# A change to a kernel

A Trainium2 kernel in raw Bass. Each change is traced through the code before it is run; then its result is given, and at the end why.

## The inputs

From the reference program:

~~~python
D_MODEL = 2048
BATCH = 1
SEQ = 256
DEPTH = 1
MEM_LEN = 256
RWKV_HEADS = 16
RWKV_HEAD_DIM = 64
RWKV_WIDTH = RWKV_HEADS * RWKV_HEAD_DIM
ATT_Q_HEADS = 16
ATT_KV_HEADS = 4
ATT_HEAD_DIM = 64
ATT_WIDTH = ATT_Q_HEADS * ATT_HEAD_DIM
ATT_KV_WIDTH = ATT_KV_HEADS * ATT_HEAD_DIM
MIX_WIDTH = RWKV_WIDTH + ATT_WIDTH
WINDOW = 128
BLOCK = 128
DECAY_RANK = 96
ICLR_RANK = 96
VRES_RANK = 64
GATE_RANK = 256
GN_EPS = 64e-5
RWKV_COLS = 3 * RWKV_WIDTH + 2 * DECAY_RANK + 2 * ICLR_RANK + GATE_RANK
IN_COLS = RWKV_COLS + ATT_WIDTH + 2 * ATT_KV_WIDTH
N_BUCKETS = 32
MAX_DISTANCE = 128
XATT_HEADS = 4
XATT_HEAD_DIM = 128
XATT_WIDTH = XATT_HEADS * XATT_HEAD_DIM
N_GROUPS = 4
EXPERTS_PER_GROUP = 8
TOP_K = 2
D_EXPERT = 512
EPS = 1e-6
NEG_INF = -1e30
kernel_name = "hymba_rwkv7_swa_hmoe_encoder"
~~~

The reference program's inputs, by name, type and shape:

~~~text
x: float32 [1, 256, 2048]
mem: float32 [1, 256, 2048]
w_in: float32 [1, 2048, 5248]
shift_prev: float32 [1, 3712]
shift_next: float32 [1, 3712]
decay_w0: float32 [1, 2, 1024]
decay_w2: float32 [1, 2, 96, 1024]
iclr_a0: float32 [1, 2, 1024]
iclr_a2: float32 [1, 2, 96, 1024]
gate_w2: float32 [1, 256, 1024]
vres_v0: float32 [0, 1024]
vres_w1: float32 [0, 1024, 64]
vres_w2: float32 [0, 64, 1024]
k_k: float32 [1, 1024]
k_a: float32 [1, 1024]
r_k: float32 [1, 1024]
ln_x_gain: float32 [1, 1024]
ln_x_bias: float32 [1, 1024]
att_sink: float32 [1, 16]
att_out_gain: float32 [1, 1024]
rel_bias_table: float32 [32, 16]
w_out: float32 [1, 2048, 2048]
norm_mix: float32 [1, 2048]
norm_xatt: float32 [1, 2048]
mem_norm: float32 [1, 2048]
xatt_wq: float32 [1, 2048, 512]
xatt_wk: float32 [1, 2048, 512]
xatt_wv: float32 [1, 2048, 512]
xatt_wo: float32 [1, 512, 2048]
norm_moe: float32 [1, 2048]
router_coarse_w: float32 [1, 2048, 4]
router_coarse_b: float32 [1, 4]
router_fine_w: float32 [1, 2048, 32]
router_fine_b: float32 [1, 4, 8]
expert_w_gate: float32 [1, 4, 8, 2048, 512]
expert_w_up: float32 [1, 4, 8, 2048, 512]
expert_w_down: float32 [1, 4, 8, 512, 2048]
final_norm: float32 [2048]
~~~

## The kernel

This version passes the check below. Parts that the changes do not touch are left out, as marked.

~~~python
import math
from contextlib import ExitStack
import numpy as np
import concourse.bass as bass
from concourse import mybir
F32 = mybir.dt.float32
I32 = mybir.dt.int32
ALU = mybir.AluOpType
ACT = mybir.ActivationFunctionType
AX = mybir.AxisListType
ds = bass.ds
P = 128
D, T, TB = 2048, 256, 2
# ... lines 14 to 22 left out
NE, NG, EPG, F = 32, 4, 8, 512
# ... lines 24 to 29 left out
ID, BO, MK, SM, SU, ON, IO, TV, LT, HB, TH, IC = 0, 128, 256, 512, 768, 896, 1024, 1088, 1092, 1156, 1157, 1161
# ... lines 31 to 71 left out
        self.before = self.base + self.n
# ... lines 73 to 80 left out
def encoder(nc, a, out):
    with ExitStack() as ctx:
        def sb(name, shape, dt=F32):
            return ctx.enter_context(nc.sbuf_tensor(name, shape, dt))
        def sem(name):
            return ctx.enter_context(nc.semaphore(name))
        ring = sb("ring", [P, 3, SLOT])
        wide = sb("wide", [P, SLOT])
        hnT = wide[:, 0:SLOT // 2].rearrange("p (c t) -> p c t", t=T)
        tokA = sb("tokA", [P, TB, D])
        rest = sb("rest", [P, 40 * T])
        rkv = rest[:, 0:24 * T].rearrange("p (c t) -> p c t", t=T)
        aa = rest[:, 24 * T:40 * T].rearrange("p (z c t) -> p z c t", z=2, t=T)
        sw = wide[:, SLOT // 2:SLOT].rearrange("p (z c t) -> p z c t", z=2, t=T)
        gg = sb("gg", [P, CT, T])
        tmp = sb("tmp", [P, 2064])
        cst = sb("cst_sb", [P, NCST])
        prm = sb("prm", [P, 208])
        dprm = sb("dprm", [P, 40])
        st = sb("st", [P, 64])
        exps = sb("exps", [P, 32])
        warm = sb("warm", [P, 1])[:]
        ps = ctx.enter_context(nc.psum_tensor("ps", [P, 8, 512], F32))
        ident = cst[:, ID:ID + P]
        tokB = sw[:].rearrange("p z c t -> p z (c t)")
        ringf = ring[:].rearrange("p s n -> p (s n)")
        tokAf = tokA[:].rearrange("p b d -> p (b d)")
        rkvf = rest[:, 0:24 * T]
        def slot_k(s, n=F):
            return ring[:, s, 0:KD * n].rearrange("p (k n) -> p k n", n=n)
        def slot_d(s):
            return ring[:, s, :].rearrange("p (k n) -> p k n", n=D)
        dw2 = rkvf[0:DR, 0:2048].rearrange("p (z c) -> p z c", z=2)
        aw2 = rkvf[0:DR, 2048:4096].rearrange("p (z c) -> p z c", z=2)
        gw2 = rkvf[:, 4096:6144].rearrange("p (k c) -> p k c", k=2)
# ... lines 116 to 122 stand in the diff
        late = ring[:, 2, :]
        bias = late[:, 0:4 * BAND].rearrange("p (i e j) -> p i e j", i=2, e=2)
        prob = late[:, 1536:2560].rearrange("p (i e j) -> p i e j", i=2, e=2)
        probT = late[:, 2560:3584].rearrange("p (i e b q) -> p i e b q", i=2, e=2, b=2)
        yaT = hnT[:, CT:KD, :]
        Vtok = hnT[:, 0:CT, :].rearrange("p c t -> p (c t)").rearrange("p (b n) -> p b n", b=2)
        relw = late[0:AH, 3584:4096]
        bucket = late[0:32, 4096:4608]
        band = late[0:AH, 4608:5120]
        relT = late[0:32, 5120:5136]
        negm = late[:, 5136:5168].rearrange("p (b h) -> p b h", b=2)
        den = late[:, 5168:5200].rearrange("p (b h) -> p b h", b=2)
        skt = late[:, 5200:5232].rearrange("p (b h) -> p b h", b=2)
        sinkb = late[:, 5232:5248]
        yajunk = late[:, 0:2048].rearrange("p (b c) -> p b c", b=2)
        ya = late[:, 5632:7680].rearrange("p (b c) -> p b c", b=2)
        sht_late = late[:, 7680:8192].rearrange("p (i t) -> p i t", t=T)
        early = ring[:, 1, :]
        GG = early[:, 0:2048].rearrange("p (g e i m t) -> p g e i m t", g=4, e=2, i=2, m=2)
        GB, GK = GG[:, :, :, 0], GG[:, :, :, 1]
        XB = early[:, 2048:3072].rearrange("p (g e n) -> p g e n", g=4, e=2)
        X = early[:, 3072:4096].rearrange("p (g m e n) -> p g m e n", g=4, m=2, e=2)
        PRN = [early[:, o:o + 1536].rearrange("p (g e k n) -> p g e k n", g=4, e=2, k=3) for o in (4096, 5632)]
        TT = early[:, 7168:7424].rearrange("p (g n) -> p g n", g=4)
        AR = late[:, 0:1024].rearrange("p (z m t) -> p z m t", z=2, m=2)
        BT = late[:, 1024:1536].rearrange("p (z t) -> p z t", z=2)
        KT = late[:, 1536:2048].rearrange("p (z t) -> p z t", z=2)
        BKh = late[:, 2048:3072].rearrange("p (m z t) -> p m z t", m=2, z=2)
        NB = late[:, 3072:4608].rearrange("p (g n) -> p g n", g=4)
        SS = late[:, 5120:5376].rearrange("p (z i n) -> p z i n", z=2, i=2)
        RH = late[:, 7680:8192].rearrange("p (g t) -> p g t", g=4)
        nrm_ = tmp[:, 0:5 * T].rearrange("p (i t) -> p i t", t=T)
        Yp, DEV, VAR, DSQ, BNS = (nrm_[:, i] for i in range(5))
        ew = tokAf[:, 0:4096].rearrange("p (i t) -> p i t", t=T)
        (KKR, SQ, CS0, CS1, Q0, Q1, QA, E_R0, E_B0, E_A0, E_R1, E_B1, E_A1, KD0, KD1, BON) = range(16)
# ... lines 158 to 216 left out
        gathered h_out landed_b up_rest dn_lo dn_hi out_done zeroed prm_tr prm_ok dve_chain dve_chain2 act_chain
        sq_done var_done std_done rw_nrm rw_vare rw_std hn_done hn_tr hn_ev_a hn_ev_v tile_mm tile_ev tile_sh lora_act
        lora_mm lora_ev v_tr v_ev rel_mm rel_ok sc_mm sc_sum sc_max pr_done pt_tr pt_ev o_mm ya_done ya_sq ya_hn
# ... lines 220 to 224 left out
        S = {n: sem(n) for n in names}
        PLACE = (ring[:, 2, :], ring[:, 0, :], rest[:, 0:SLOT], ring[:, 1, :])
# ... lines 227 to 234 left out
        def rows(eng, part, done="par_in"):
# ... lines 236 to 244 left out
            eng.wait_ge(S["zeroed"], 1)
# ... lines 246 to 248 left out
        def _(sp):
# ... lines 250 to 253 left out
            for n in range(19):
                s = where[n]
                src, w = stream[n]
                dst = slot_d(s) if w == D else slot_k(s, w)
# ... lines 258 to 266 left out
                if n in (3, 4):
                    for j in range(4):
                        d = dst[:, :, P * j:P * j + P].rearrange("p k (e n) -> p k e n", e=2)
# ... lines 270 to 272 left out
                else:
                    sp.dma_start(dst, src).then_inc(landed[s], 16)
            def gate_up(m, name, e):
                sp.dma_start(PLACE[m % 4], a[name][ds(e, 1)].rearrange("o (p k) n -> p (o k n)", p=P)).then_inc(PLACE_SEM[m % 4], 16)
            def down(m, e):
                dst = PLACE[m % 4].rearrange("p (h x) -> p h x", h=2)
                src = a["wd"][ds(e, 1)].rearrange("o (h p c) n -> p (o h) (c n)", h=2, p=P)
                sp.dma_start(dst, src).then_inc(PLACE_SEM[m % 4], 16)
# ... lines 281 to 284 left out
            def quad(q, j0, begins=False, ends=False):
                for r in range(4):
# ... lines 287 to 294 left out
                    elif ends and r == 3:
                        for h, done in ((0, PLACE_SEM[2]), (1, S["up_rest"])):
                            c = slice(SLOT // 2 * h, SLOT // 2 * h + SLOT // 2)
# ... lines 298 to 301 left out
                    if ends and r == 3:
                        last = a["wd"][NE - 1].rearrange("(h p c) n -> p h c n", h=2, p=P)
                        for n, h, done in ((0, 0, PLACE_SEM[3]), (0, 1, S["dn_lo"]), (1, 0, S["dn_hi"]), (1, 1, S["dn_hi"])):
                            c = slice(D // 2 * n, D // 2 * n + D // 2)
# ... lines 306 to 314 left out
            for q in range(4):
                dst = PLACE[3].rearrange("p (k q n) -> p k q n", q=4, n=F)[:, :, q]
                src = a["wg"][1].rearrange("(p k q) n -> p k q n", p=P, q=4)[:, :, q]
                sp.wait_ge(S["xw_mm"], 2 * q + 2)
                sp.dma_start(dst, src).then_inc(S["gate_rest"] if q < 3 else PLACE_SEM[3], 16)
# ... lines 320 to 328 left out
            for part, k0, k1 in ((1, 0, 4), (2, 4, 8), (3, 8, KD - KA)):
                c = slice(F * k0, F * k1)
# ... lines 331 to 337 left out
                    sp.wait_ge(S["m_up"], 2)
                sp.dma_start(in_d(1)[:, k, :], rows_[:, k // 2, k % 2, :]).then_inc(S["dn_lo"] if k < 3 else PLACE_SEM[1], 16)
            for n in range(2):
                c = slice(D // 2 * n, D // 2 * n + D // 2)
                src = a["wg"][2].rearrange("(p k r) n -> p k (r n)", p=P, r=D // F)
                sp.wait_ge(S["m_dn"], 2 + n)
                sp.dma_start(in_d(2)[:, :, c], src[:, :, c]).then_inc(S["gate_rest"] if n == 0 else PLACE_SEM[2], 16)
            sp.wait_ge(S["m_gate"], 3)
            gate_up(7, "wu", 2)
            sp.wait_ge(S["m_up"], 3)
            down(8, 2)
            sp.wait_ge(S["m_dn"], 5)
            gate_up(9, "wg", 3)
            sp.wait_ge(S["m_gate"], 4)
            gate_up(10, "wu", 3)
            sp.wait_ge(S["m_up"], 4)
            down(11, 3)
            with sp.Fori(1, NE // 4 - 1) as q:
                quad(q, 4 * q)
            quad(NE // 4 - 1, NE - 4, ends=True)
            with sp.If(blocks > 1):
                with sp.Fori(1, blocks) as b:
                    quad(0, b * NE, begins=True)
                    with sp.Fori(1, NE // 4 - 1) as q:
                        quad(q, b * NE + 4 * q)
                    quad(NE // 4 - 1, b * NE + (NE - 4), ends=True)
            ov = out.rearrange("(b p) d -> p b d", p=P)
            for b in range(TB):
                for n, done in ((0, "fin_a"), (1, "fin_o")):
                    q = slice(D // 2 * n, D // 2 * n + D // 2)
                    sp.wait_ge(S[done], 2 * b + 2)
                    sp.dma_start(ov[:, b, q], tokA[:, b, q]).then_inc(S["out_done"], 16)
            sp.wait_ge(S["out_done"], 16 * 4)
        @block.gpsimd
        def _(pool):
            pool.memset(warm, 1.0)
            pool.memset(praw[:, :, :], 0.0).then_inc(S["zeroed"], 1)
            pool.memset(raw[:, :, 0:1], 0.0)
# ... lines 376 to 383 stand in the diff
            pool.dma_start(sinkb, bass.AP(tensor=a["att_sink"].tensor, offset=0, ap=[[0, P], [1, AH]])).then_inc(S["rel_in"], 16)
            pool.wait_ge(S["rel_ok"], 1)
            pool.dma_start(wrel.ap(), relw).then_inc(S["wrel_out"], 16)
            pool.wait_ge(S["wrel_out"], 16)
            for jq in range(8):
                if jq >= 2:
                    pool.wait_ge(S["sc_sum"], 2 * jq - 2)
                toep = bass.AP(tensor=wrel, offset=512 * (8 * (jq // 4) + jq % 4), ap=[[1, P], [4 * 512, 2], [1, BAND]])
                pool.dma_start(bias[:, jq % 2], toep).then_inc(S[f"bias_in{jq % 2}"], 16)
            pool.wait_ge(S["ya_done"], 18)
            pool.wait_ge(S["ya_sq"], 3)
            pool.memset(late[:, 3072:5632], 0.0).then_inc(S["zeroed"], 1)
            eye = cst[:, IC:IC + CH].unsqueeze(1).broadcast_to([P, 2, CH])
            for n in range(4 * CT):
                pool.wait_ge(S["rw_mask"], n + 1)
                pool.tensor_tensor(PRN[1][:, n % 4, :, 1, :], GB[:, n % 4, :, 0, :], eye, ALU.add).then_inc(S["rw_r1"], 1)
            pool.wait_ge(S["rw_tte"], 4 * CT)
            pool.dma_start(tokA[:], a["x"].rearrange("(b p) d -> p b d", p=P)).then_inc(S["x2_in"], 16)
            pool.dma_start(memtok, a["mem"].rearrange("(b p) d -> p b d", p=P)).then_inc(S["mem_in"], 16)
            pool.wait_ge(S["hn_tr"], 16)
            pool.dma_start(gain_fin, bass.AP(tensor=a["final_norm"].tensor, offset=0, ap=[[0, P], [1, D]])).then_inc(S["gain_in"], 16)
            pool.dma_start(wr[:, :, 0:NG], a["wc"].rearrange("(k p) n -> p k n", p=P)).then_inc(S["route_in"], 16)
            pool.dma_start(wr[:, :, NG:NR], a["wf"].rearrange("(k p) n -> p k n", p=P)).then_inc(S["route_in"], 16)
            pool.dma_start(gain_moe, a["norm_moe"].rearrange("(p k) -> p k", p=P)).then_inc(S["route_in"], 16)
            pool.dma_start(rb[:, 0:NG], bass.AP(tensor=a["bc"].tensor, offset=0, ap=[[0, P], [1, NG]])).then_inc(S["route_in"], 16)
            pool.dma_start(rb[:, NG:NR], bass.AP(tensor=a["bf"].tensor, offset=0, ap=[[0, P], [1, NE]])).then_inc(S["route_in"], 16)
            for n in range(8):
                q, b = n // 2, n % 2
                pool.wait_ge(S["xw_add"], n + 1)
                pool.tensor_copy(tokB[:, b, :].rearrange("p (k q) -> p k q", k=KD)[:, :, 32 * q:32 * q + 32],
# ... lines 414 to 420 stand in the diff
                                        bounds_check=T - 1, oob_is_err=False).then_inc(S["gathered"], 16)
            pool.wait_ge(S["r_cnt"], 1)
            pool.wait_ge(S["m_tr"], 1)
            gather()
            pool.wait_ge(S["r_cntv"], 1)
            blocks = pool.value_load(nblk[0:1, 0:1], min_val=1, max_val=T // CAP)
            with pool.Fori(0, blocks) as b:
                with pool.Fori(0, NE // 2) as d:
                    duo = b * (NE // 2) + d
                    pool.wait_ge(S["gathered"], 16 * duo + 16)
                    pool.sem_inc(S["pool_step"], 1)
                    pool.wait_ge(S["r_cnt"], duo + 2)
                    pool.wait_ge(S["m_tr"], 4 * duo + 5)
                    pool.sem_inc(S["pool_step"], 1)
                    gather()
            pool.wait_ge(S["gathered"], blocks * (8 * NE) + 16)
        def stat(n, k):
            return st[:, n * 6 + 2 * k:n * 6 + 2 * k + 2]
        LORA_BANKS = ((2, 3, 4), (5, 6, 7))
        NORMS = [(tokA, tokB, tokB, hnT, P_MIX), (memtok, tokB, memtok, memT, P_MEM),
                 (tokA, tokB, tokB, hnT, P_XATT)]
        S_BANK = (4, 0)
        WO_BANK, TR_BANK = (0, 1, 2, 3, 4, 5, 0, 1), (0, 1, 2, 3, 4, 5, 2, 3)
        @block.scalar
        def _(act):
            ac = Chain(act, S["act_chain"])
            A = nc.scalar.activation
            act.dma_start(cst[:], a["cst"]).then_inc(S["cst_in"], 16)
            rows(act, 0)
            A(warm, warm, ACT.Sqrt)
            def squares(n, ready, value):
                src, junk = NORMS[n][0], NORMS[n][1]
                act.wait_ge(ready, value)
                for b in range(TB):
                    A(junk[:, b, :], src[:, b, :], ACT.Square, accum_out=stat(n, 0)[:, b:b + 1]).then_inc(S["sq_done"], 1)
            def std(n, turn_):
                act.wait_ge(S["var_done"], turn_)
                A(stat(n, 2), stat(n, 1), ACT.Sqrt).then_inc(S["std_done"], 1)
            def turned(n):
                dst, g = NORMS[n][3], NORMS[n][4]
                for k in range(2, KD, 4):
                    act.wait_ge(S["hn_tr"], KD // 2 * n + k // 2 + 1)
                    for c in (k, k + 1):
                        src = ps[:, k // 2, T * (c % 2):T * (c % 2) + T]
                        ins = A(dst[:, c, :], src, ACT.Copy, scale=prm[:, g + c:g + c + 1])
                    ins.then_inc(S["hn_ev_a"], 1)
            for b in range(TB):
                act.wait_ge(S[f"x_in{b}"], 16)
                A(tokB[:, b, :], tokA[:, b, :], ACT.Square, accum_out=stat(0, 0)[:, b:b + 1]).then_inc(S["sq_done"], 1)
                act.wait_ge(S["first_var"], b + 1)
                A(stat(0, 2)[:, b:b + 1], stat(0, 1)[:, b:b + 1], ACT.Sqrt).then_inc(S["first_std"], 1)
            act.wait_ge(S["prm_ok"], 1)
            turned(0)
            def tile_raw(m, n, rows_):
                act.wait_ge(S["tile_mm"], m + 1)
                if n >= 2:
                    act.wait_ge(S["tile_sh"], n - 1)
                A(raw[0:rows_, n % 2, 1:T + 1], ps[0:rows_, m % 2, 0:T], ACT.Copy).then_inc(S["tile_ev"], 1)
            def lora_out(c):
                act.wait_ge(S["lora_mm"], c + 1)
                b0, b1, b2 = LORA_BANKS[c % 2]
                for z in range(2):
                    A(sw[:, z, c, :], ps[:, b0, T * z:T * z + T], ACT.Sigmoid, bias=prm[:, P_W0 + 8 * z + c:P_W0 + 8 * z + c + 1])
                    A(aa[:, z, c, :], ps[:, b1, T * z:T * z + T], ACT.Sigmoid, bias=prm[:, P_A0 + 8 * z + c:P_A0 + 8 * z + c + 1])
                A(gg[:, c, :], ps[:, b2, 0:T], ACT.Copy).then_inc(S["lora_ev"], 1)
            act.wait_ge(S["zeroed"], 2)
            for m in range(6):
                tile_raw(m, m, DR if m < 4 else P)
# ... lines 489 to 501 stand in the diff
                    A(qT[:, m - 10, :], src, ACT.Copy).then_inc(S["tile_ev"], 1)
                if m > 10:
                    lora_out(m - 11)
            lora_out(CT - 1)
            def pt_out(i):
# ... lines 507 to 513 stand in the diff
                for e in range(2):
                    h = 8 * (jq // 4) + jq % 4 + 4 * e
                    ins = A(prob[:, i % 2, e, :], prob[:, i % 2, e, :], ACT.Exp, bias=negm[:, qb, h:h + 1],
                            accum_out=den[:, qb, h:h + 1])
                ins.then_inc(S["pr_done"], 1)
            gam = exps[:, 0:8]
            def exponential(p, n, now=False):
                if n == 0:
                    act.wait_ge(S["rw_q"], p + 1)
                if n == 3 and not now:
                    act.wait_ge(S["rw_gnow"], p)
                if n == 4 and not now:
                    act.wait_ge(S["rw_prep"], p)
                if n in (3, 7):
                    q = slice(0, 3) if n == 3 else slice(5, 8)
                    A(gam[:, q], exps[:, 16:19] if n == 3 else exps[:, 28:31], ACT.Exp, scale=-C0).then_inc(S["rw_exp"], 1)
                elif n < 8:
                    to, of, sign = ((E_R0, Q0, -1), (E_B0, Q0, 1), (E_A0, QA, -1), None, (E_R1, Q1, -1), (E_B1, Q1, 1), (E_A1, CS1, 1))[n]
                    A(ew[:, to], ew[:, of], ACT.Exp, scale=sign * C0)
            def key_norm(p):
                act.wait_ge(S["rw_n2e"], p + 1)
                A(ew[:, SQ], ew[:, SQ], ACT.Sqrt).then_inc(S["rw_nrm"], 1)
            def head_std(p):
                act.wait_ge(S["rw_vare"], p + 1)
                A(VAR, VAR, ACT.Sqrt).then_inc(S["rw_std"], 1)
            for j in range(24):
                tile_raw(18 + j, 6 + j, P)
                if 1 <= j <= 16:
                    pt_out(j - 1)
                if j < 16:
                    exp_scores(j)
                if j == 17:
                    act.wait_ge(S["sc_sum"], 17)
                    A(skt, skt, ACT.Exp).then_inc(S["ya_sq"], 1)
                if j == 18:
                    act.wait_ge(S["ya_done"], 18)
                    for b in range(TB):
                        A(yajunk[:, b, :], ya[:, b, :], ACT.Square, accum_out=stat(4, 0)[:, b:b + 1]).then_inc(S["ya_sq"], 1)
                if j == 20:
                    for n in range(8):
                        exponential(0, n, now=True)
                    std(4, 1)
                if j == 21:
                    key_norm(0)
            for c in range(CT):
                act.wait_ge(S["ya_tr"], c // 2 * 2 + 2)
                A(yaT[:, c, :], ps[:, 2 + c // 2, T * (c % 2):T * (c % 2) + T], ACT.Copy,
# ... lines 561 to 567 stand in the diff
                    A(warm, warm, ACT.Sqrt)
                for g in range(4):
                    act.wait_ge(S["rw_x0"], 4 * p + g + 1)
                    A(XB[:, g], ps[:, 2 * g:2 * g + 2, 0:P], ACT.Copy)
                    A(NB[:, g], ps[:, 2 * g, P:F], ACT.Copy).then_inc(S["rw_x0ev"], 1)
                for n in range(24):
                    l, g = n // 4, n % 4
                    if n == 7:
                        continue
                    act.wait_ge(S["rw_pt"], 24 * p + n + 1)
                    k = (slice(0, 3, 2), slice(0, 3), slice(0, 3), slice(0, 3), slice(1, 3), slice(1, 2))[l]
                    got = ps[:, 2 * g:2 * g + 2, 0:3 * CH].rearrange("p e (k n) -> p e k n", k=3)
                    A(PRN[(l + 1) % 2][:, g, :, k], got[:, :, k], ACT.Copy).then_inc(S["rw_pte"], 1)
                    if n == 9:
                        if not first:
                            head_std(p - 1)
                        if not last:
                            key_norm(p + 1)
                for g in range(4):
                    act.wait_ge(S["rw_xf"], 4 * p + g + 1)
                    A(X[:, g].rearrange("p m e n -> p e m n"), ps[:, 2 * g:2 * g + 2, 0:P].rearrange("p e (m n) -> p e m n", m=2),
                      ACT.Copy).then_inc(S["rw_xe"], 1)
                if next_:
                    A(warm, warm, ACT.Exp)
                    act.wait_ge(S["rw_tte"], 4 * p + 1)
                    for n in range(3):
                        exponential(p + 2, n)
                for i in range(3):
                    for z in range(2):
                        act.wait_ge(S["rw_s"], 6 * p + 2 * i + z + 1)
                        A(SS[:, z, i % 2, :], ps[:, S_BANK[i % 2] + 2 * z, T:T + CH], ACT.Copy).then_inc(S["rw_se"], 1)
                if next_:
                    for n in range(3, 8):
                        exponential(p + 2, n)
            pair_(0, True, False, True)
            with act.Fori(0, CT - 3) as i:
# ... lines 604 to 612 left out
            for f in range(4):
                act.wait_ge(S["xk_mm"], f + 1)
                A(kxT[:, f, :], ps[:, f, 0:T], ACT.Copy).then_inc(S["xk_ev"], 1)
            for b in range(TB):
                act.wait_ge(S["xk_mm"], 5 + b)
                A(vx[:, b, :], ps[:, 4 + b, :], ACT.Copy).then_inc(S["xk_ev"], 1)
            turned(2)
            def queries(f):
                act.wait_ge(S["xk_mm"], 7 + f)
                A(qxT[:, f, :], ps[:, f % 2, 0:T], ACT.Copy).then_inc(S["xk_ev"], 1)
            def exp_head(h):
                act.wait_ge(S["xs_max"], h + 1)
                for b in range(TB):
                    k = 2 * h + b
                    A(xp[:, h, b, :], ps[:, 2 + h % 2, T * b:T * b + T], ACT.Exp, bias=exps[:, 8 + k:9 + k], scale=XD ** -0.5,
                      accum_out=exps[:, 16 + k:17 + k]).then_inc(S["xs_exp"], 1)
            def head_turned(h):
                act.wait_ge(S["xs_tr"], h + 1)
                A(xpT[:, h].rearrange("p b t -> p (b t)"), ps[:, 4 + h % 2, :], ACT.Copy).then_inc(S["xs_trev"], 1)
            def head_out(h):
                act.wait_ge(S["xo_mm"], h + 1)
                A(oT[:, h, :], ps[:, 6 + h % 2, 0:T], ACT.Copy).then_inc(S["xo_ev"], 1)
# ... lines 635 to 652 left out
            def rows_turned(n, c0=0):
# ... lines 654 to 656 left out
                A(hnT[:, k:k + 4 - c0, P * b:P * b + P], src, ACT.Copy).then_inc(S["r_ev"], 1)
# ... lines 658 to 675 left out
            with act.Fori(0, blocks) as b:
# ... lines 677 to 679 left out
                def table(d):
                    duo = b * (NE // 2) + d
                    act.wait_ge(S["r_tab"], duo + 1)
                    for e in range(2):
                        for h in range(2):
                            ins = A(tab[CAP * h:CAP * h + CAP, ds(2 * d + e, 1)].rearrange("p o v -> p (o v)"),
                                    ps[CAP * e:CAP * e + CAP, 6, 3 * e:3 * e + 3], ACT.Copy)
                    ins.then_inc(S["r_tabok"], 1)
                def turned_rows(j, duo):
                    act.wait_ge(S["r_oht"], duo + 1)
                    act.wait_ge(S["comb"], 4 * j + 4)
                    for e in range(2):
                        for h in range(2):
                            ins = A(OHT[CAP * h:CAP * h + CAP, e], ps[CAP * e:CAP * e + CAP, 7, 0:T], ACT.Copy)
                    ins.then_inc(S["r_ohtok"], 1)
                def job(d, i, first=False, last=False):
# ... lines 696 to 709 left out
                    A(ysb[:, 0:F], ps[:, 4, :], ACT.Copy).then_inc(S["m_ya"], 1)
                    if last:
# ... lines 712 to 717 left out
                        A(ysb[:, F:2 * F], ps[:, 5, :], ACT.Copy).then_inc(S["m_yv"], 1)
# ... lines 719 to 738 left out
            for t in range(TB):
                for h in range(2):
                    A(fin_part(t, h, 0), gained[:, t, F * h:F * h + F], ACT.Copy, scale=stat(5, 2)[:, t:t + 1]).then_inc(S["fin_a"], 1)
        @block.vector
        def _(dve):
# ... lines 744 to 750 left out
            def normed(n):
                src, _, dst, _, _ = NORMS[n]
                dve.wait_ge(S["sq_done"], 2 * n + 2)
                rstd(n, D, EPS, n + 1)
                for b in range(TB):
                    ins = V.tensor_scalar(dst[:, b, :], src[:, b, :], stat(n, 2)[:, b:b + 1], None, ALU.mult)
                    if b == 0:
                        dc.add(ins)
                    else:
                        ins.then_inc(S["hn_done"], 1)
            vals = rt[:, 516:708].rearrange("p (b e v) -> p b e v", b=2, e=NE)
            def block_rstd(n, b, turn_):
                one = slice(b, b + 1)
# ... lines 764 to 766 left out
            def turned(n):
                dst, g = NORMS[n][3], NORMS[n][4]
                for k in range(0, KD, 4):
                    dve.wait_ge(S["hn_tr"], KD // 2 * n + k // 2 + 1)
                    for c in (k, k + 1):
                        src = ps[:, k // 2, T * (c % 2):T * (c % 2) + T]
                        ins = V.tensor_scalar(dst[:, c, :], src, prm[:, g + c:g + c + 1], None, ALU.mult)
                    ins.then_inc(S["hn_ev_v"], 1)
            for b in range(TB):
                one = slice(b, b + 1)
                dve.wait_ge(S["sq_done"], b + 1)
                V.tensor_scalar(stat(0, 1)[:, one], stat(0, 0)[:, one], 1.0 / D, EPS, ALU.mult, ALU.add).then_inc(S["first_var"], 1)
                dve.wait_ge(S["first_std"], b + 1)
                dc.link(V.reciprocal(stat(0, 2)[:, one], stat(0, 2)[:, one]))
                V.tensor_scalar(tokB[:, b, :], tokA[:, b, :], stat(0, 2)[:, one], None, ALU.mult).then_inc(S[("first_hn", "hn_done")[b]], 1)
                if b == 0:
                    dve.wait_ge(S["prm_tr"], 1)
                    V.tensor_copy(prm[:, 0:208], ps[:, 7, 0:208]).then_inc(S["prm_ok"], 1)
            dve.wait_ge(S["prm_ok"], 1)
            turned(0)
            dc.link(V.tensor_tensor(dprm[:, 0:30], prm[:, P_SP:P_SP + 30], prm[:, P_SN:P_SN + 30], ALU.add))
            dc.link(V.tensor_scalar(dprm[:, 0:30], dprm[:, 0:30], -1.0, 1.0, ALU.mult, ALU.add))
            dc.link(V.tensor_scalar(dprm[:, 30:38], prm[:, P_KA:P_KA + 8], -1.0, 1.0, ALU.mult, ALU.add))
            def shift(m, n, dst, col, rows_, scratch):
                dve.wait_ge(S["tile_ev"], m + 1)
                r, o = raw[0:rows_, n % 2], scratch[0:rows_, n % 2]
                dc.link(V.tensor_scalar(o, r[:, 1:T + 1], dprm[0:rows_, col:col + 1], None, ALU.mult))
                dc.link(V.scalar_tensor_tensor(o, r[:, 0:T], prm[0:rows_, P_SP + col:P_SP + col + 1], o, ALU.mult, ALU.add))
                V.scalar_tensor_tensor(dst, r[:, 2:T + 2], prm[0:rows_, P_SN + col:P_SN + col + 1], o, ALU.mult, ALU.add).then_inc(S["tile_sh"], 1)
            dve.wait_ge(S["hn_done"], 1)
            for m in range(6):
                rows_ = DR if m < 4 else P
                shift(m, m, lact[0:rows_, m, :], 24 + m, rows_, sht)
            dve.wait_ge(S["rel_mm"], 1)
            V.tensor_tensor(relw, ps[0:AH, 2, :], band, ALU.add).then_inc(S["rel_ok"], 1)
            def o_out(i):
                jq, qb = i // 2, i % 2
# ... lines 804 to 810 stand in the diff
                hs = slice(h, h + 5, 4)
                if qb == 0:
                    dve.wait_ge(S[f"bias_in{jq % 2}"], 16 * (jq // 2 + 1))
                dve.wait_ge(S["sc_mm"], i + 1)
                if i >= 2:
                    dve.wait_ge(S["pt_tr"], i - 1)
# ... lines 817 to 823 stand in the diff
                dc.link(V.tensor_tensor(negm[:, qb, hs], negm[:, qb, hs], sinkb[:, hs], ALU.max))
                V.tensor_scalar(negm[:, qb, hs], negm[:, qb, hs], -1.0, None, ALU.mult).then_inc(S["sc_max"], 1)
            def projected(j):
                shift(18 + j, 6 + j, rkv[:, j, :], j, P, sht if j < 17 else sht_late)
            dve.wait_ge(S["lora_ev"], CT)
            dve.wait_ge(S["rel_in"], 64)
            for j in range(18):
                projected(j)
                if j >= 2:
                    o_out(j - 2)
                if j < 16:
                    biased(j)
            dve.wait_ge(S["sc_max"], 16)
            V.tensor_tensor(skt, negm, sinkb.unsqueeze(1).broadcast_to([P, 2, AH]), ALU.add).then_inc(S["sc_sum"], 1)
            projected(18)
            dve.wait_ge(S["ya_sq"], 1)
            dc.link(V.tensor_tensor(den, den, skt, ALU.add))
            dc.link(V.reciprocal(den, den))
            dve.wait_ge(S["ya_done"], 16)
            for b in range(TB):
                y4 = ya[:, b, :].rearrange("p (h n) -> p h n", n=64)
                V.tensor_tensor(y4, y4, den[:, b, :].unsqueeze(2).broadcast_to([P, AH, 64]), ALU.mult).then_inc(S["ya_done"], 1)
            gam, gam_now = exps[:, 0:8], exps[:, 8:16]
            th = exps[:, 20:28]
            def of(base, p):
                return prm[:, ds(p + base, 1)]
            def tile_of(arr, p):
                return arr[:, ds(p, 1), :].rearrange("p o t -> p (o t)")
            def halves(f):
                for e in range(2):
                    f(e, slice(CH * e, CH * e + CH))
            def keys(p):
                dc.link(V.tensor_scalar(ew[:, KKR], tile_of(rkv, p + 8), of(P_KK, p), None, ALU.mult))
                V.tensor_tensor(ew[:, SQ], ew[:, KKR], ew[:, KKR], ALU.mult).then_inc(S["rw_sq"], 1)
            def sums(p, z):
                dc.add(V.tensor_tensor_scan(ew[:, CS0 + z], cst[:, SM:SM + T], tile_of(sw[:, z], p), 0.0, ALU.mult, ALU.add))
# ... lines 860 to 863 left out
            def about():
# ... lines 865 to 869 left out
                dc.add(V.tensor_tensor(exps[:, 16:19], th[:, 0:3], th[:, 1:4], ALU.add))
                dc.add(V.tensor_tensor(exps[:, 28:31], th[:, 4:7], th[:, 5:8], ALU.add))
# ... lines 872 to 1062 left out
            for n in range(8):
                b, q = n % 2, slice(F * (n // 2), F * (n // 2) + F)
# ... lines 1065 to 1069 left out
            for h in range(XH):
                dve.wait_ge(S["xs_mm"], h + 1)
                m_ = exps[:, 8 + 2 * h:10 + 2 * h]
# ... lines 1073 to 1075 left out
                dn = exps[:, 16 + 2 * h:18 + 2 * h]
# ... lines 1077 to 1096 left out
            for n in range(8):
                b, q = n % 2, slice(F * (n // 2), F * (n // 2) + F)
# ... lines 1099 to 1292 left out
        def _(pe):
            mm = nc.tensor.matmul
            tr = nc.tensor.transpose
# ... lines 1296 to 1298 left out
            for i in range(2):
                ins = tr(ps[:, 7, P * i:P * i + P], praw[:, i, :], ident)
            ins.then_inc(S["prm_tr"], 1)
            def turn(n):
                src = NORMS[n][2]
                for k in range(KD):
                    for b in range(TB):
                        o = T * (k % 2) + P * b
                        ins = tr(ps[:, k // 2, o:o + P], src[:, b, P * k:P * k + P], ident)
# ... lines 1308 to 1312 left out
            for b in range(TB):
                pe.wait_ge(S[("first_hn", "hn_done")[b]], 1)
                for k in range(KD):
                    o = T * (k % 2) + P * b
                    ins = tr(ps[:, k // 2, o:o + P], tokB[:, b, P * k:P * k + P], ident)
# ... lines 1318 to 1321 left out
            def tile(m, w):
                rows_ = w(0)
                if m >= 2:
                    pe.wait_ge(S["tile_ev"], m - 1)
# ... lines 1326 to 1335 left out
            def lora_up(c):
# ... lines 1337 to 1343 left out
                q = slice(P * c, P * c + P)
                for z in range(2):
                    mm(ps[:, b0, T * z:T * z + T], dw2[:, z, q], lact[0:DR, z, :], start=True, stop=True)
                    mm(ps[:, b1, T * z:T * z + T], aw2[:, z, q], lact[0:DR, 2 + z, :], start=True, stop=True)
                for k in range(2):
                    ins = mm(ps[:, b2, 0:T], gw2[:, k, q], lact[:, 4 + k, :], start=k == 0, stop=k == 1)
                ins.then_inc(S["lora_mm"], 1)
            landing(0)
            for m in range(4):
                tile(m, cols(0, 384, DR * m, DR))
            leave(0, 4)
            landing(1)
            for m in range(4, 6):
                tile(m, cols(1, 256, P * (m - 4), P))
            leave(1, 6)
            landing(2)
            for m in range(6, 8):
                tile(m, cols(2, F, P * (m - 6), P))
            for b in range(TB):
                pe.wait_ge(S["tile_ev"], 7 + b)
                for k in range(KD):
                    ins = mm(ps[:, b, 0:T], hnT[:, k, P * b:P * b + P], slot_k(2)[:, k, T:2 * T], start=k == 0, stop=k == KD - 1)
                ins.then_inc(S["tile_mm"], 1)
            leave(2, 10)
            for i in range(CT):
                n = 3 + i // 4
                if i % 4 == 0:
                    landing(n)
                tile(10 + i, cols(where[n], F, P * (i % 4), P))
                if i % 4 == 3:
                    leave(where[n], 11 + i)
                if i == 0:
                    pe.wait_ge(S["rel_in"], 64)
                    mm(ps[0:AH, 2, :], relT, bucket, start=True, stop=True).then_inc(S["rel_mm"], 1)
                else:
                    lora_up(i - 1)
            lora_up(CT - 1)
            def scores(i):
# ... lines 1382 to 1405 stand in the diff
            for j in range(24):
                n = 5 + j // 4
                if j % 4 == 0:
                    landing(n)
                tile(18 + j, cols(where[n], F, P * (j % 4), P))
                if j % 4 == 3:
                    leave(where[n], 19 + j)
                if j == 0:
                    pe.wait_ge(S["lora_ev"], CT)
                if 2 <= j <= 17:
                    values(j - 2)
                if 1 <= j <= 16:
                    turn_p(j - 1)
                if j < 16:
                    scores(j)
                if j == 20:
                    pe.wait_ge(S["rw_sq"], 1)
                    mm(ps[:, 7, 0:T], ones2, ew[:, SQ], start=True, stop=True).then_inc(S["rw_n2"], 1)
                if j == 22:
                    pe.wait_ge(S["rw_bonus_in"], 1)
                    mm(ps[:, 7, 0:T], ones2, ew[:, BON], start=True, stop=True).then_inc(S["rw_bon"], 1)
            pe.wait_ge(S["ya_done"], 18)
            pe.wait_ge(S["ya_hn"], 2)
            for c in range(CT):
                for b in range(TB):
                    o = T * (c % 2) + P * b
                    ins = tr(ps[:, 2 + c // 2, o:o + P], ya[:, b, P * c:P * c + P], ident)
                ins.then_inc(S["ya_tr"], 1)
            def v_turn(n):
                b = n % 2
                if n < 2:
                    pe.wait_ge(S["rw_prep"], 1)
                else:
                    pe.wait_ge(S["v_ev"], n - 1)
                    pe.wait_ge(S["tile_sh"], 30)
                for c in range(4):
                    ins = tr(ps[:, 6 + b, P * c:P * c + P], rkv[:, 16 + 4 * (n // 2) + c, P * b:P * b + P], ident)
# ... lines 1443 to 1445 left out
            def half_of(c):
                return slice(CH * c, CH * c + CH)
            def pair_(p, first, last):
                pe.wait_ge(S["rw_prep"], p + 1)
                for g in range(4):
                    z, b = g // 2, g % 2
                    if g == 0 and first:
                        pe.wait_ge(S["tile_ev"], 42)
# ... lines 1454 to 1461 left out
                    for i, keys_ in enumerate((BT, KT)):
                        for c in range(2):
                            t = slice(P * b + CH * c, P * b + CH * c + CH)
# ... lines 1465 to 1478 left out
                def turned_keys(g):
                    z, b = g // 2, g % 2
                    pe.wait_ge(S["rw_v0"], 4 * p + g + 1)
                    for e, r, q, o in tiles():
                        f, t = half_of(e), P * b + CH * r
                        ins = mm(ps[o, 2 * g + e, CH:P], AR[f, z, 0, t:t + CH], ident[f, f], start=True, stop=True)
                    ins.then_inc(S["rw_x0"], 1)
                for g in range(4):
                    z, b = g // 2, g % 2
                    pe.wait_ge(S["rw_mask"], 4 * p + g + 1)
                    for e, r, q, _ in tiles():
                        mm(ps[q, 2 * g, P + CH * e:P + CH * e + CH], GB[q, g, e, 0, :], ident[q, q], start=True, stop=True)
                    for e, r, q, o in tiles():
                        mm(ps[o, 2 * g + e, 0:CH], GK[q, g, e, 0, :], value(q, b, e), start=True, stop=True)
                    for m in range(2):
                        ins = tr(ps[:, 2 * g, T + P * m:T + P * m + P], BKh[:, m, z, P * b:P * b + P], ident)
# ... lines 1495 to 1498 left out
                for n in range(24):
# ... lines 1500 to 1524 left out
                    for e, r, q, o in tiles():
                        ins = mm(ps[o, 2 * g + e, CH:P], ident[q, q], src[q, g, e, 1, :], start=False, stop=True)
# ... lines 1527 to 1629 left out
            pe.wait_ge(S["hn_done"], 2)
# ... lines 1631 to 1651 left out
            pe.wait_ge(S["hn_done"], 3)
# ... lines 1653 to 1662 left out
            def head_turn(h):
# ... lines 1664 to 1666 left out
                for m in range(TB):
                    for b in range(TB):
                        o = T * m + P * b
                        ins = tr(ps[:, 4 + h % 2, o:o + P], xp[:, h, b, P * m:P * m + P], ident)
# ... lines 1671 to 1695 left out
            def attended(n, heads=range(XH)):
                b, q = n % 2, slice(F * (n // 2), F * (n // 2) + F)
# ... lines 1698 to 1703 left out
            def row_turn(n):
# ... lines 1705 to 1710 left out
                for i in range(4):
                    o = F * (n // 2) + P * i
                    bank = TR_BANK[n] + (n == 7 and i >= 2)
                    ins = tr(ps[:, bank, P * i:P * i + P], tokA[:, b, o:o + P], ident)
# ... lines 1715 to 1768 left out
            def turn(duo, i):
# ... lines 1770 to 1772 left out
                for k in range(4 * i, 4 * i + 4):
                    ins = tr(ps[:, 2 + i % 2, P * (k % 4):P * (k % 4) + P], xg[:, P * k:P * k + P], ident)
# ... lines 1775 to 1793 left out
            def combine(i, q, banks):
                n, t = q // 2, q % 2
                for h in range(2):
                    rows_ = slice(CAP * h, CAP * h + CAP)
# ... lines 1798 to 1815 left out
            with pe.Fori(0, blocks) as b:
                def job(quad, r, first=False, last=False):
# ... lines 1818 to 1865 left out
                    if i == 0:
                        pe.wait_ge(S["r_cnt"], duo + 1)
                        for t in range(TB):
                            ins = tr(ps[:, 7, P * t:P * t + P], OH[:, t].rearrange("p e c -> p (e c)"), ident)
# ... lines 1870 to 1878 left out
                    for c in range(2):
                        ins = tr(ps[:, 6, P * c:P * c + P], hg[:, c:T:2], ident)
# ... lines 1881 to 1950 left out
~~~

## The check

Each version is built for the chip and then run in the instruction-level simulator with its race detector on. The run must end, and the outputs must be finite and agree with the reference within bounds. A version can fail by a data race, a semaphore race, a deadlock, NaN or inf, wrong values, a read of memory that it has not written, or a refusal by the build. The simulator fills memory that was never written with NaN and refuses most reads of bytes that still belong to an earlier tile.

## Change 1, to the kernel above

~~~diff
--- before.py
+++ after.py
@@ -116,7 +116,7 @@
         lact = tmp[:, 0:1536].rearrange("p (i t) -> p i t", t=T)
         raw = tmp[:, 1536:2052].rearrange("p (i t) -> p i t", t=T + 2)
         qT = tokAf[:, 0:2048].rearrange("p (i t) -> p i t", t=T)
-        kx = tokAf[:, 2048:3072].rearrange("p (g e t) -> p g e t", g=2, e=2)
+        kx = tokAf[:, 2048:2560].rearrange("p (g t) -> p g t", g=2)
         vtok = tokAf[:, 3072:3584].rearrange("p (b n) -> p b n", b=2)
         sht = tokAf[:, 3584:4096].rearrange("p (i t) -> p i t", t=T)
         praw = ring[:, 2, 0:256].rearrange("p (i n) -> p i n", i=2)
@@ -376,8 +376,6 @@
             pool.memset(raw[:, :, T + 1:T + 2], 0.0).then_inc(S["zeroed"], 1)
             pool.memset(exps[:, 0:8], 0.0)
             rows(pool, 2, "par_in_pool")
-            pool.wait_ge(S["hn_done"], 1)
-            pool.memset(tokAf[:, 2048:3072], 0.0).then_inc(S["zeroed"], 1)
             pool.wait_ge(used[2], 1)
             for dst, src in ((bucket, a["bucket"]), (relT, a["rel_bias_table"]), (band, a["band"])):
                 pool.dma_start(dst, src).then_inc(S["rel_in"], 16)
@@ -414,7 +412,7 @@
                                  tokA[:, b, F * q:F * q + F].rearrange("p (q k) -> p k q", k=KD)).then_inc(S["r_rows"], 1)
             pool.wait_ge(S["r_mm"], 1)
             pool.memset(xg, 0.0).then_inc(S["zeroed"], 1)
-            pool.wait_ge(S["zeroed"], 5)
+            pool.wait_ge(S["zeroed"], 4)
             pool.wait_ge(S["h_out"], 16 * TB)
             def gather():
                 pool.indirect_dma_start(xg, None, h_dram.ap(), bass.IndirectOffsetOnAxis(sidx[:, 0:1], 0),
@@ -489,13 +487,11 @@
             act.wait_ge(S["tile_sh"], 6)
             A(lact[0:DR, 0:2, :], lact[0:DR, 0:2, :], ACT.Tanh).then_inc(S["lora_act"], 1)
             A(lact[:, 4:6, :], lact[:, 4:6, :], ACT.Sigmoid).then_inc(S["lora_act"], 1)
-            act.wait_ge(S["zeroed"], 3)
             for m in range(6, 18):
                 act.wait_ge(S["tile_mm"], m + 1)
                 src = ps[:, m % 2, 0:T]
                 if m < 8:
-                    A(kx[0:64, m - 6, 0, :], src[0:64], ACT.Copy)
-                    A(kx[64:128, m - 6, 1, :], src[64:128], ACT.Copy).then_inc(S["tile_ev"], 1)
+                    A(kx[:, m - 6, :], src, ACT.Copy).then_inc(S["tile_ev"], 1)
                 elif m < 10:
                     A(vtok[:, m - 8, :], src, ACT.Copy).then_inc(S["tile_ev"], 1)
                 else:
@@ -507,7 +503,7 @@
                 act.wait_ge(S["pt_tr"], i + 1)
                 if i >= 2:
                     act.wait_ge(S["o_mm"], i - 1)
-                A(probT[:, i % 2].rearrange("p e b q -> p (e b q)"), ps[:, 6 + i % 2, :], ACT.Copy).then_inc(S["pt_ev"], 1)
+                A(probT[:, i % 2].rearrange("p e b q -> p (e b q)"), ps[:, 7, :], ACT.Copy).then_inc(S["pt_ev"], 1)
             def exp_scores(i):
                 jq, qb = i // 2, i % 2
                 act.wait_ge(S["sc_max"], i + 1)
@@ -561,7 +557,7 @@
                   scale=prm[:, P_AG + c:P_AG + c + 1]).then_inc(S["ya_ev"], 1)
             def pair_(p, first, last, next_):
                 if first:
-                    act.wait_ge(S["zeroed"], 4)
+                    act.wait_ge(S["zeroed"], 3)
                     for n in range(8):
                         exponential(1, n)
                 if not last:
@@ -804,7 +800,7 @@
                 h = 8 * (jq // 4) + jq % 4
                 dve.wait_ge(S["o_mm"], i + 1)
                 dst = ya[:, qb, :].rearrange("p (h n) -> p h n", n=64)[:, h:h + 5:4, :]
-                V.tensor_copy(dst, ps[:, 2 + i % 2, 0:P].rearrange("p (e n) -> p e n", e=2)).then_inc(S["ya_done"], 1)
+                V.tensor_copy(dst, ps[:, 2, 0:P].rearrange("p (e n) -> p e n", e=2)).then_inc(S["ya_done"], 1)
             def biased(i):
                 jq, qb = i // 2, i % 2
                 h = 8 * (jq // 4) + jq % 4
@@ -817,7 +813,7 @@
                 pr = prob[:, i % 2]
                 last = BAND - 1 - (P if qb == 0 else 0)
                 keys = slice(last, last - T if last >= T else None, -1)
-                V.scalar_tensor_tensor(pr, ps[:, 4 + i % 2, :].rearrange("p (e j) -> p e j", e=2), 0.125,
+                V.scalar_tensor_tensor(pr, ps[:, 3 + 2 * (i % 2):5 + 2 * (i % 2), 0:T], 0.125,
                                        bias[:, jq % 2, :, keys], ALU.mult, ALU.add).then_inc(S["sc_sum"], 1)
                 dve.wait_ge(S["sc_sum"], i + 1)
                 dc.link(V.tensor_reduce(negm[:, qb, hs], pr, AX.X, ALU.max))
@@ -1382,24 +1378,27 @@
                 jq, qb = i // 2, i % 2
                 if i >= 2:
                     pe.wait_ge(S["sc_sum"], i - 1)
-                mm(ps[:, 4 + i % 2, :], qT[:, jq, P * qb:P * qb + P], kx[:, jq // 4].rearrange("p e t -> p (e t)"), start=True, stop=True).then_inc(S["sc_mm"], 1)
+                for e in range(2):
+                    q = slice(64 * e, 64 * e + 64)
+                    ins = mm(ps[:, 3 + 2 * (i % 2) + e, 0:T], qT[q, jq, P * qb:P * qb + P], kx[q, jq // 4, :], start=True, stop=True)
+                ins.then_inc(S["sc_mm"], 1)
             def turn_p(i):
                 pe.wait_ge(S["pr_done"], i + 1)
-                if i >= 2:
-                    pe.wait_ge(S["pt_ev"], i - 1)
+                if i >= 1:
+                    pe.wait_ge(S["pt_ev"], i)
                 for e in range(2):
                     for b in range(TB):
                         o = P * (2 * e + b)
-                        ins = tr(ps[:, 6 + i % 2, o:o + P], prob[:, i % 2, e, P * b:P * b + P], ident)
+                        ins = tr(ps[:, 7, o:o + P], prob[:, i % 2, e, P * b:P * b + P], ident)
                 ins.then_inc(S["pt_tr"], 1)
             def values(i):
                 G = i // 8
                 pe.wait_ge(S["pt_ev"], i + 1)
-                if i >= 2:
-                    pe.wait_ge(S["ya_done"], i - 1)
+                if i >= 1:
+                    pe.wait_ge(S["ya_done"], i)
                 for e in range(2):
                     for b in range(TB):
-                        ins = mm(ps[:, 2 + i % 2, 64 * e:64 * e + 64], probT[:, i % 2, e, b, :],
+                        ins = mm(ps[:, 2, 64 * e:64 * e + 64], probT[:, i % 2, e, b, :],
                                  vtok[:, b, 64 * (2 * G + e):64 * (2 * G + e) + 64], start=b == 0, stop=b == 1)
                 ins.then_inc(S["o_mm"], 1)
             ones2 = cst[:, BO:BO + P]
~~~

### Trace

1. Hunks in order.
- `kx` becomes `tokAf[:, 2048:2560]`, shape [P, 2, 256].
- Pool loses `pool.wait_ge(S["hn_done"], 1)` and the `tokAf[:, 2048:3072]` memset that raised `zeroed`.
- The Pool wait before the gather goes from `zeroed` 5 to 4.
- ACT loses `act.wait_ge(S["zeroed"], 3)`, and two half copies into `kx` become one.
- `pt_out` reads bank 7 only.
- The wait in `pair_` goes from `zeroed` 4 to 3.
- `o_out` reads bank 2 only.
- `biased` reads banks 3+2(i%2) and the next, columns 0:256.
- `scores` becomes two K=64 matmuls into those banks, `turn_p` uses bank 7, and `values` uses bank 2 with tighter waits.

2. Values. The old `kx` held rows 0:64 in block e=0 and rows 64:128 in block e=1, with zeros elsewhere, so block e was a K=64 product. The new code takes `qT[q, jq, ...]` and `kx[q, jq // 4, :]` with q = 0:64 or 64:128, which is the same sum. For i=0, e=0 goes to bank 3 and e=1 to bank 4; for i=1, banks 5 and 6; for i=15, jq=7, qb=1, group 1, banks 5 and 6. The read `ps[:, 3 + 2 * (i % 2):5 + 2 * (i % 2), 0:T]` is [P, 2, 256], matching `pr` and `bias[:, jq % 2, :, keys]`. The heads line up.

3. Legality. Each matmul writes 256 fp32 in one bank, and both operands start at partition 0 or 64. Two row tiles may not share a bank at once, as the Trainium skill's PSUM page says; here e=0 and e=1 have separate banks. The DVE instruction has one PSUM input. No build objection appears.

4. Can `scores` overwrite a bank being read? `scores(2)` waits `sc_sum` 1, raised by `biased(0)` on its read of banks 3 and 4. `scores(15)` waits `sc_sum` 14, raised by `biased(13)`. Before `scores(0)`, PE waits `lora_ev` CT, so the LORA reads of banks 2 to 7 are over.

5. Bank 7. `turn_p(1)` waits `pt_ev` 1, raised by `pt_out(0)`; `turn_p(15)` waits 15. `pt_out(i)` waits `pt_tr` i+1. The matmul into bank 7 at j=20 follows `values(15)` at j=17, which waited `pt_ev` 16, so the last ACT read is finished. `probT` keeps two slots; `pt_out(2)` waits `o_mm` 1, covering `values(0)`.

6. Bank 2. `values(1)` waits `ya_done` 1 from `o_out(0)`, and `values(15)` waits 15. `o_out(i)` waits `o_mm` i+1. The later `ya_tr` transposes into banks 2 to 5 follow `ya_done` 18. No collision remains.

7. Do the tighter waits close a cycle? PE trip j=3 runs `values(1)`, `turn_p(2)`, `scores(3)`.
- `values(1)` needs `pt_out(1)` from ACT trip 2 and `o_out(0)` from DVE trip 2.
- `turn_p(2)` needs `exp_scores(2)` from ACT trip 2 and `pt_out(1)`.
- ACT trip 2 needs `turn_p(1)` from PE trip 2 and `biased(2)` from DVE trip 2.
- DVE trip 2 needs `values(0)`, `scores(2)` and tile 20.

Every edge goes to trip 2, so PE trip j depends on trips j-1 or earlier. Of these three calls trip 17 runs only `values(15)`, needing `pt_ev` 16 from ACT trip 16 and `o_out(14)` from DVE trip 16. No cycle.

8. Count of `zeroed`. The increments now are praw (1), raw (2), `late[:, 3072:5632]` (3), xg (4). The printed waits are 1, 2, 3 and 4 and agree. Waits in left-out lines cannot be judged.

9. Does `kx` still follow the readers of `tokA`? ACT's first write waits `tile_sh` 6; the DVE shifts come after `dve.wait_ge(S["hn_done"], 1)`, which follows both normalisations. The ACT squares were observed through `sq_done`. This is ordered without the memset. Columns 2560:3072 have no printed reader under `kx`.

10. The lost Pool `hn_done` wait. The next line is `pool.wait_ge(used[2], 1)`, before DMAs into `late`. The `leave` body is left out; by position it follows the tiles on slot 2, hence the turned activations. No loss there.

11. What else did the removed increment publish? The Pool order is: raw memset with `zeroed` 2, then `pool.memset(exps[:, 0:8], 0.0)` with no increment, then `rows(pool, 2, ...)`, then formerly the `kx` memset with `zeroed` 3. That third increment was the first on a Pool compute instruction after the `exps` memset, and ACT waited for it. Both are gone. Who touches `exps[:, 0:8]` next? `gam = exps[:, 0:8]`, and at j=20 `exponential(0, n, now=True)` runs `A(gam[:, q], ..., ACT.Exp)` on 0:3 and 5:8.

12. Is another path left to that write? The next Pool compute increment is `zeroed` 3 on the `late` memset, and ACT waits for it only in `pair_(0, ...)`, after j=20. `zeroed` 2 precedes the `exps` memset. What remains is Pool-issued DMAs: `par_in_pool`, `rel_in`, `wrel_out`, `bias_in`. Their semaphores report that those transfers landed, not that an earlier memset did. The Trainium skill's PSUM page says the sequencer waits only for dispatch of earlier instructions, and its GPSIMD page says completion gates only what waits on the instruction's semaphore. The kernel treats Pool memset then Pool DMA as unordered elsewhere: the xg memset is followed by `pool.wait_ge(S["zeroed"], 4)` before `gather()`.

13. So the memset of `exps[:, 0:8]` and ACT's write of `gam` touch the same bytes with no printed semaphore path between them. In time the memset is far earlier, so values would be right; only ordering is lost. Whether the detector carries Pool program order through a DMA's semaphore is not shown, which leaves a pass possible.

14. Weighing. The attention rewrite closes: values, banks, slots and waits agree. The single open place is the unpublished `exps` memset, which would be met first, at ACT j=20, as a write-write race. The forecast is a data race, with substantial doubt, because Pool DMA issue order may be accepted as ordering.

Verdict before the run: it fails with a data race (chance of passing: 48 in 100).

### Result

The version failed with a data race.

~~~text
RaceCondition: Single-core race (core 0)
WRITE(exps) without proper synchronization with prior op WRITE(exps) which is Pool instruction #9, but this WRITE is only synchronized with Pool instructions through #8.
Prior Instruction I-485 :  PL Memset out=[dt.float32@exps_set:[[32, 128], [1, 8]]] mode=Const constant=0 
Current Instruction I-958 : ACT Activation out=[dt.float32@exps_set:[[32, 128], [1, 3]]] in=[dt.float32@exps_set+16:[[32, 128], [1, 3]], 0, -0.6065306597126334, 0] func=ActivationFunctionType.Exp  update:S[rw_exp]++1
~~~

## Trying a fix

Steps 11 to 13 found this: Pool instruction #9, I-485, is the `exps[:, 0:8]` memset; #8 is the raw memset raising `zeroed` 2; I-958 is ACT's first `gam` Exp. Placing the memset before #8's increment publishes it through ACT's existing `zeroed` 2 wait, with counts unchanged.

~~~diff
--- before.py
+++ after.py
@@ -374,6 +374,6 @@
             pool.memset(praw[:, :, :], 0.0).then_inc(S["zeroed"], 1)
             pool.memset(raw[:, :, 0:1], 0.0)
+            pool.memset(exps[:, 0:8], 0.0)
             pool.memset(raw[:, :, T + 1:T + 2], 0.0).then_inc(S["zeroed"], 1)
-            pool.memset(exps[:, 0:8], 0.0)
             rows(pool, 2, "par_in_pool")
             pool.wait_ge(used[2], 1)
~~~

ACT waits for `zeroed` 2 before its first `tile_raw`, well before `gam` is written, and that increment now follows the `exps` memset, as it already follows the first raw memset. The counts 1 to 4 stay as they are. The banks, slots and waits of the attention change close in the printed code. The remaining risk is a left-out line that relied on the removed increment or on the old count, or a second race behind this one. A pass is likely. Chance of passing: 86 in 100.

The patched version passed the check.

The pass confirms that moving the `exps` memset ahead of the increment that ACT already waits for closes the race, and that no printed or left-out line needed the old `zeroed` counts; the patched version was not run on a chip. The patch cures the fault, adds no wait and gives up no part of the change. The `raw` increment now comes one small memset later. The printed code shows no other place to mend.

## Why change 1 failed

A wait on a semaphore that a compute instruction raises covers that instruction and the earlier compute instructions of its engine, not a later one that raises nothing. A DMA's semaphore reports that its transfer landed, not that an earlier compute instruction of the issuing engine did when that engine has neither waited for it nor drained. The check applies this when it credits ACT with Pool's work only up to a given instruction. Before the change, the increment on the `kx` memset stood behind the `exps` memset, and ACT's wait for it protected the `gam` writes.

Whether the order is missing for a chip too is not shown; the Trainium skill calls the engines unsynchronized. Yet the memset is issued far earlier, so whether the bytes would ever come out wrong is not run.

The trace in hindsight. The forecast was right, and by the true cause. Steps 11 and 12 decided it.

The doubt in step 13, whether Pool order is carried through a Pool DMA's semaphore, is settled for this kernel by the message: ACT was not credited with the memset. The patched version leaves every bank, slot and wait of the attention rewrite as it was, so the conclusions of steps 2 to 7 stand for the simulator. Steps 8 and 10 rested partly on left-out lines; step 10 inferred the `leave` body from its position.

To carry over. When a change removes a semaphore increment or a wait on it, list every instruction of the raising engine that the wait covered, and find what else orders each before the next conflicting access on another engine.
